# A change to a kernel

A Trainium2 kernel in Tile. Each change is traced through the code before it is run; then its result is given, and at the end why.

## The inputs

From the reference program:

~~~python
D_MODEL = 1024
BATCH = 1
SEQ = 128
DEPTH = 1
DEC_BATCH = 1
DEC_SEQ = 1024
PAST_LEN = 128
GRID_W = 64
HEAD_DIM = 64
ATTN_WIDTH = D_MODEL // 2
N_Q_HEADS = ATTN_WIDTH // HEAD_DIM
N_KV_HEADS = N_Q_HEADS // 4
KV_GROUP = N_Q_HEADS // N_KV_HEADS
AXIS_DIM = HEAD_DIM // 2
ROPE_THETA = 10000.0
ATTN_SCALE = HEAD_DIM ** -0.5
Q_BLOCK = 128
MLSTM_WIDTH = D_MODEL - ATTN_WIDTH
MLSTM_HEADS = 4
MLSTM_DK = MLSTM_WIDTH // MLSTM_HEADS
MLSTM_DV = MLSTM_DK
CHUNK = 128
D_FF = -(-8 * D_MODEL // (3 * 256)) * 256
EPS = 1e-6
F32 = jnp.float32
SPLIT_WIDTHS = [N_Q_HEADS * HEAD_DIM, N_KV_HEADS * HEAD_DIM, N_KV_HEADS * HEAD_DIM,
                MLSTM_WIDTH, MLSTM_WIDTH, MLSTM_WIDTH, MLSTM_WIDTH, 4 * MLSTM_HEADS]
N_IN = sum(SPLIT_WIDTHS)
SPLIT_POINTS = [int(v) for v in np.cumsum(SPLIT_WIDTHS)[:-1]]
kernel_name = 'hybrid_gqa_mlstm_diffusion_step'
_drawn_inputs = setup_inputs
def setup_inputs(seed: int = 0) -> dict:
    key = jax.random.key(seed)
    ks = jax.random.split(key, 24)
    nrm = lambda k, shape, s=1.0: jax.random.normal(k, shape, F32) * s
    base_gate = jnp.array([0.0, 1.0, 0.0, 1.0], F32)[:, None] * jnp.linspace(3.0, 6.0, MLSTM_HEADS, dtype=F32)[None, :]
    return {
        'x_prompt': nrm(ks[0], (BATCH, SEQ, D_MODEL)),
        'x_sample': nrm(ks[1], (DEC_BATCH, DEC_SEQ, D_MODEL)),
        'cache_k': nrm(ks[2], (DEC_BATCH, DEPTH, PAST_LEN, N_KV_HEADS, HEAD_DIM)),
        'cache_v': nrm(ks[3], (DEC_BATCH, DEPTH, PAST_LEN, N_KV_HEADS, HEAD_DIM)),
        'state_C': nrm(ks[4], (DEC_BATCH, DEPTH, 2, MLSTM_HEADS, MLSTM_DK, MLSTM_DV), 0.1),
        'state_n': nrm(ks[5], (DEC_BATCH, DEPTH, 2, MLSTM_HEADS, MLSTM_DK), 0.1),
        'state_m': nrm(ks[6], (DEC_BATCH, DEPTH, 2, MLSTM_HEADS), 0.5),
        'c': nrm(ks[7], (DEC_BATCH, D_MODEL)),
        'c_ctx': nrm(ks[8], (D_MODEL,)),
        'w_ada': nrm(ks[9], (DEPTH, D_MODEL, 6 * D_MODEL), 0.5 * D_MODEL ** -0.5),
        'b_ada': nrm(ks[10], (DEPTH, 6 * D_MODEL), 0.02),
        'norm1_w': 1.0 + nrm(ks[11], (DEPTH, D_MODEL), 0.05),
        'w_in': nrm(ks[12], (DEPTH, D_MODEL, N_IN), D_MODEL ** -0.5),
        'gate_bias': base_gate + nrm(ks[13], (DEPTH, 4, MLSTM_HEADS), 0.1),
        'q_norm_w': 1.0 + nrm(ks[14], (DEPTH, HEAD_DIM), 0.05),
        'k_norm_w': 1.0 + nrm(ks[15], (DEPTH, HEAD_DIM), 0.05),
        'mlstm_norm_w': 1.0 + nrm(ks[16], (DEPTH, MLSTM_WIDTH), 0.05),
        'w_out': nrm(ks[17], (DEPTH, D_MODEL, D_MODEL), D_MODEL ** -0.5),
        'norm2_w': 1.0 + nrm(ks[18], (DEPTH, D_MODEL), 0.05),
        'w_gu': nrm(ks[19], (DEPTH, D_MODEL, 2 * D_FF), D_MODEL ** -0.5),
        'w_down': nrm(ks[20], (DEPTH, D_FF, D_MODEL), D_FF ** -0.5),
        'final_norm_w': 1.0 + nrm(ks[21], (D_MODEL,), 0.05),
    }
def setup_inputs(seed=0):
    import zlib
    import numpy as np
    out = dict(_drawn_inputs(seed))
    spreads = {}
    factors = {'cache_k': 8.0,
     'cache_v': 8.0,
     'state_C': 8.0,
     'state_n': 8.0,
     'state_m': 8.0,
     'q_norm_w': 8.0,
     'mlstm_norm_w': 8.0,
     'norm2_w': 3.832}
    for name, (base, spread) in spreads.items():
        noise = np.random.default_rng([zlib.crc32(name.encode()), seed]).standard_normal(out[name].shape)
        drawn = base * np.exp(spread * noise) if base else spread * noise
        out[name] = __import__('jax').numpy.asarray(drawn.astype(out[name].dtype))
    for name, factor in factors.items():
        out[name] = (out[name] * factor).astype(out[name].dtype)
    return out
~~~

## The kernel

This version passes the check below. Parts that the changes do not touch are left out, as marked.

~~~python
import math
from contextlib import ExitStack, nullcontext
import concourse.bass as bass
import concourse.tile as tile
from concourse import mybir
from concourse._compat import with_exitstack
F32 = mybir.dt.float32
F32R = mybir.dt.float32r
F16 = mybir.dt.float16
BF16 = mybir.dt.bfloat16
I32 = mybir.dt.int32
AF = mybir.ActivationFunctionType
ALU = mybir.AluOpType
AX = mybir.AxisListType
PSUM = bass.MemoryType.PSUM
DRAM = bass.MemoryType.DRAM
P = 128
D = 1024
KD = D // P
NB = 9
NBL = 8
TOK = NB * P
NQ = 8
NKV = 2
HD = 64
NH = 4
N_IN = 2832
D_FF = 2816
NF = D_FF // P
EPS = 1e-6
CB = 3
# ... lines 32 to 38 stand in the diff
PAIRS = [(0, 1), (2, 3), (4,), (5, 6), (7, 8)]
NG = 3
CSB = 20
SINGLES = [(b,) for b in range(NB)]
DOWNWARD = [(0,)] + [(b,) for b in range(NB - 1, 0, -1)]
@with_exitstack
def hybrid_step(ctx: ExitStack, tc: tile.TileContext, I: dict, O: dict):
    nc = tc.nc
    mm = nc.tensor.matmul
    act = nc.scalar.activation
    dve = nc.vector
    pool = nc.gpsimd
    dma = nc.sync.dma_start
# ... lines 52 to 54 left out
    def nm(s):
        uid[0] += 1
        return f"{s}_{uid[0]}"
    def weave(main, side, n_main, n_side):
        due = 0.0
        for units in main:
            due += n_side / n_main * (units or 1)
            while due >= 1.0:
                next(side, None)
                due -= 1.0
    def emit(gen):
        for _ in gen:
            pass
# ... lines 68 to 83 left out
    w_down = I["w_down"][0]
    cp = ctx.enter_context(tc.tile_pool(name="cp", bufs=1, reuse_waits="tile"))
    rowp = ctx.enter_context(tc.tile_pool(name="rowp", bufs=1, reuse_waits="tile"))
    wp = ctx.enter_context(tc.tile_pool(name="wpi", bufs=1, reuse_waits="tile"))
    drp = ctx.enter_context(tc.tile_pool(name="drp", bufs=1, space=DRAM, reuse_waits="tile"))
    es_b = ExitStack()
    psum = {"mm": es_b.enter_context(tc.tile_pool(name="pB", bufs=4, space=PSUM, reuse_waits="tile"))}
    turn_of = [0]
    def bank():
        turn_of[0] += 1
        at = psum["mm"] if "mm1" not in psum or turn_of[0] % 4 else psum["mm1"]
        return at.tile([P, 512], F32, name=nm("mm"), tag="mm")
    q_d = [drp.tile([P, 512], F32, name=f"q_d{b}") for b in range(NB)]
    hm_d = [drp.tile([P, NH, CT] if c else [CT, 512], F32, name=f"hm_d{c}") for c in range(NCH)]
    g_d = drp.tile([2, 2, D], F32, name="g_d")
    o_d = [drp.tile([P, 512], F32, name=f"o_d{i}") for i in range(2 * CB)]
    x1_d = [drp.tile([P, D], F32, name=f"x1_d{i}") for i in range(CB)]
# ... lines 101 to 104 left out
    def bc(ap, axis, shape):
        return ap.unsqueeze(axis).to_broadcast(shape)
    def rsqrt(tp, ss, n, inv, cap=16, plus=EPS):
        v = tp.tile([P, cap], F32, name=nm("rv"), tag="rv", bufs=2)[:, :n]
        y = tp.tile([P, cap], F32, name=nm("ry"), tag="ry", bufs=2)[:, :n]
        t = tp.tile([P, cap], F32, name=nm("rt"), tag="rt", bufs=2)[:, :n]
        h = tp.tile([P, cap], I32, name=nm("rh"), tag="rh", bufs=2)[:, :n]
        dve.tensor_scalar(out=v, in0=ss, scalar1=inv, scalar2=plus, op0=ALU.mult, op1=ALU.add)
        dve.tensor_scalar(out=h, in0=v.bitcast(I32), scalar1=1, scalar2=None, op0=ALU.logical_shift_right)
        dve.tensor_scalar(out=y.bitcast(I32), in0=h, scalar1=-1, scalar2=0x5F3759DF, op0=ALU.mult, op1=ALU.add)
# ... lines 115 to 119 left out
    def sub(out, full, hi, eng):
        (dve if eng == "dve" else pool).tensor_tensor(out=out, in0=full, in1=hi, op=ALU.subtract)
    loaded = {"n": 0}
    homes = {}
    raw_tags = ["iraw1"]
    piece_tags = ["wl", "ipair1", "ipair0", "wq", "iraw0"]
    def raw_tile():
        loaded["raw"] = (loaded.get("raw", -1) + 1) % (2 * len(raw_tags))
        return wp.tile([P, 1024], F32, name=nm("raw"), tag=raw_tags[loaded["raw"] // 2], bufs=2)
    def load_piece(srcs, shape, raw=None, own=None, tally=None):
        a, b = shape
        n = a * b
        def view(t):
            return t[:, :n].rearrange("p (a b) -> p a b", b=b)
        raw = raw_tile() if raw is None else raw
        if not own:
            loaded["n"] = (loaded["n"] + 1) % len(piece_tags)
            tag = piece_tags[loaded["n"]]
            at = homes.get(tag, wp)
            own = [at.tile([P, 1024], F32R, name=nm(t), tag=tag, bufs=2) for t in ("whi", "wlo")]
        hi, lo = own
        for part, ap_ in srcs:
            loaded["piece"] = dma(part(view(raw)), ap_).ins
        nc.scalar.copy(hi[:, :n], raw[:, :n])
# ... lines 144 to 150 stand in the diff
    def behind(key):
        return tc.issue_after(loaded[key]) if key in loaded else nullcontext()
    def powers(v, n):
        v = v[0:n]
        dve.tensor_scalar(out=v[:, 0:1], in0=v[:, 0:1], scalar1=2.0 ** -16, scalar2=None, op0=ALU.max)
# ... lines 156 to 166 stand in the diff
        mm(ps[:, 0:2], one, v[:, 2:4], start=True, stop=True)
        dve.tensor_copy(out, ps[:, 0:2])
        yield
    class Scaled:
        def __init__(self, srcs, shape, raws=None):
            self.srcs, self.shape, self.raws = srcs, shape, raws
        def ready(self):
            a, b = self.shape
            n = self.n = a * b
            raws = self.raws or [wp.tile([P, 1024], F32, name=nm("iraw"), tag=f"iraw{j // 2}", bufs=2) for j, _ in enumerate(self.srcs)]
            self.raws = raws
            for raw, src in zip(raws, self.srcs):
                for part, ap_ in src:
                    dma(part(raw[:, :n].rearrange("p (a b) -> p a b", b=b)), ap_)
            yield
            t = gp.tile([P, 20], F32, name=nm("isc"), tag="isc", bufs=3)
            for j, raw in enumerate(raws):
                for i in range(2):
                    with behind("evac"):
                        act(jkw[:, 0 : n // 2], raw[:, i * n // 2 : (i + 1) * n // 2], AF.Abs, accum_out=t[:, 12 + 2 * j + i : 13 + 2 * j + i])
                yield
            dve.tensor_reduce(out=t[:, 4:5], in_=t[:, 12:20], axis=AX.X, op=ALU.max)
            yield from power_scale(gp, one1, t[:, 4:5], t[:, 6:8])
            self.t, self.scale = t, t[:, 6:7]
# ... lines 191 to 196 left out
        def pairs(self, dve_every=2):
            out = []
            n, b = self.n, self.shape[1]
            for j, raw in enumerate(self.raws):
                w = wp.tile([P, 2, 1024], F16, name=nm("ipair"), tag=f"ipair{j // 2}", bufs=2)
                hi, lo = w[:, 0, :n], w[:, 1, :n]
                if j % dve_every == 0:
                    act(hi, raw[:, :n], AF.Copy, scale=self.scale)
                    dve.scalar_tensor_tensor(out=lo, in0=raw[:, :n], scalar=self.scale, in1=hi, op0=ALU.mult, op1=ALU.subtract)
                else:
                    act(raw[:, :n], raw[:, :n], AF.Copy, scale=self.scale)
                    nc.scalar.copy(hi, raw[:, :n])
                    sub(lo, raw[:, :n], hi, "dve")
                out.append(tuple(v.rearrange("p (a b) -> p a b", b=b) for v in (hi, lo)))
            return out
        def part(self, tiles, cs):
            b = self.shape[1]
            for j, (raw, w) in enumerate(zip(self.raws, tiles)):
                hi, lo, v = (t.rearrange("p (a b) -> p a b", b=b)[:, :, cs] for t in (w[:, 0], w[:, 1], raw))
                if j % 2 == 0 or cs.start == 0:
                    act(hi, v, AF.Copy, scale=self.scale)
                    dve.scalar_tensor_tensor(out=lo, in0=v, scalar=self.scale, in1=hi, op0=ALU.mult, op1=ALU.subtract)
                else:
                    act(v, v, AF.Copy, scale=self.scale)
                    nc.scalar.copy(hi, v)
                    sub(lo, v, hi, "dve")
# ... lines 223 to 237 left out
    hTp = es1.enter_context(tc.tile_pool(name="hTp", bufs=1, reuse_waits="tile"))
# ... lines 239 to 254 left out
    p0 = es0.enter_context(tc.tile_pool(name="p0", bufs=1, reuse_waits="tile"))
# ... lines 256 to 265 left out
    x3 = [p0.tile([P, CB, D], F32, name=f"x3_{c}") for c in range(NCH)]
# ... lines 267 to 275 left out
    next(kvg_steps)
    ada_w = [[awp.tile([P, D], F32, name=f"aw0_{n}_{k}") for k in range(KD)] for n in range(2)]
    for n, j, w in ((0, 0, D), (1, 0, 512), (1, 1, 512)):
        for k in range(KD):
            dma(ada_w[n][k][:, j * w : (j + 1) * w], w_ada[k * P : (k + 1) * P, n * D + j * w : n * D + (j + 1) * w])
    for b in range(2 * CB, NB):
        load_x(b)
    ps = bank()
# ... lines 284 to 286 left out
    ps = bank()
# ... lines 288 to 292 left out
    act(thc, cT, AF.Tanh, scale=0.5)
# ... lines 294 to 307 left out
    dve.tensor_reduce(out=strip_sel, in_=ident.rearrange("p (s x) -> p x s", s=4)[:, 0:2, :], axis=AX.X, op=ALU.add)
    def modulation(out, n, j, ps):
        o = out[:, 4 * j : 4 * j + 4, :]
        c = n * KD + 4 * j
        loaded["cols"] = dve.tensor_tensor(out=o, in0=ps[:, 0:8].rearrange("p (k c) -> p k c", c=2), in1=bc(bcol[:, c : c + 4], 2, [P, 4, 2]), op=ALU.add).ins
# ... lines 313 to 315 left out
    def strip_products(ps, k, silp, rows, turn=0):
        s = (k + turn) % 4
        mm(ps[32 * s : 32 * s + 32, :], silp[:, k, :], rows, start=(k < 4), stop=(k >= 4), tile_position=(0, 32 * s))
    def cols_from_strips(out, n, j, part, new):
        ps = new()
# ... lines 321 to 323 left out
    def normalise(c):
        ssx = p0.tile([P, CB], F32, name=f"ssx{c}")
        for i in range(CB):
            jk = p0.tile([P, D], BF16, name=nm("jk"), tag="jk", bufs=2)
            act(jk, x3[c][:, i], AF.Square, accum_out=ssx[:, i : i + 1])
        rs = rsqrt(p0, ssx, CB, 1.0 / D)
        for i in range(CB):
            dve.tensor_scalar(out=x3[c][:, i], in0=x3[c][:, i], scalar1=rs[:, i : i + 1], scalar2=None, op0=ALU.mult)
    def turn(c):
        for i in range(CB):
            x = x3[c][:, i]
            pss = []
            for half in range(2):
# ... lines 337 to 340 left out
                pss.append(ps)
# ... lines 342 to 346 left out
    emit(kvg_steps)
# ... lines 348 to 362 left out
    hT = [(hTp if c < 2 else rowp).tile([P, 2, KD, CT], F16, name=f"hT{c}", tag=f"hT{c}" if c < 2 else "b4") for c in range(NCH)]
    hTh, hTl = [t[:, 0] for t in hT], [t[:, 1] for t in hT]
    with hot(300):
        dve.tensor_reduce(out=hs2, in_=shift1, axis=AX.XY, op=ALU.max, apply_absolute_value=True)
        dve.tensor_reduce(out=hbd, in_=scale1, axis=AX.XY, op=ALU.max, apply_absolute_value=True)
        dve.scalar_tensor_tensor(out=hbd, in0=hbd, scalar=float(D) ** 0.5, in1=hs2, op0=ALU.mult, op1=ALU.add)
        emit(power_scale(gp, one1, hbd, hsc[:, 2:4]))
# ... lines 370 to 381 left out
    def ada_rest(ns, silp, new_a4, new_part, new_row, early=2, whole=False, store=dma):
        def rows_of(n, j, q, half):
            a4 = new_a4()
            lo = n * D + j * 512 + q * 256
            dma(a4, w_ada[half * 512 : half * 512 + 512, lo : lo + 256].rearrange("(k p) n -> p k n", p=P))
# ... lines 387 to 389 left out
        for u, (n, j, q, half) in enumerate(units):
            if u + early < len(units):
                ahead.append(rows_of(*units[u + early]))
# ... lines 393 to 408 left out
            lo = n * D + j * 512
            row = new_row()
            dma(row, I["b_ada"][0:1, lo : lo + 512].to_broadcast([2, 512]))
# ... lines 412 to 428 left out
    groups_in = [Scaled([[(full_view, rows_of(j)[:, :, 0:512])] for j in range(4)], (2, 512))] + [head_group(h) for h in range(NH)]
    steps = groups_in[0].ready()
    next(steps)
    def linear_tok(pieces, c0, n, evac, groups=PAIRS, new=bankA):
        for grp in groups:
            banks = [new() for _ in grp]
            for k in range(KD):
                wh, wl = pieces[k // 2]
                for ps, b in zip(banks, grp):
                    c, i = divmod(b, CB)
                    sl = slice(i * P, (i + 1) * P)
                    ah, al = hTh[c][:, k, sl], hTl[c][:, k, sl]
                    mm(ps[:, :n], ah, wh[:, k % 2, c0 : c0 + n], start=(k == 0), stop=False)
# ... lines 442 to 446 left out
    def evac_kvg(b, ps):
# ... lines 448 to 450 left out
        for t in range(2):
            g4, b4 = (v.rearrange("p (d t h) -> p d t h", d=2, t=2)[:, :, t] for v in (ps[:, 256:272], gbias))
            dve.scalar_tensor_tensor(out=Gv[:, :, t, 4 * b : 4 * b + 4], in0=g4, scalar=kvg.inv, in1=b4, op0=ALU.mult, op1=ALU.add)
    def features(c):
        v = x3[c].rearrange("p b (k x) -> p k b x", k=KD)
        hh, hl = (t[c].rearrange("p k (b x) -> p k b x", b=CB) for t in (hTh, hTl))
# ... lines 457 to 481 left out
    mlp = es1.enter_context(tc.tile_pool(name="mlp", bufs=1, reuse_waits="tile"))
    mwh = mlp.tile([P, 512], F32, name="mwh")
    for tag, shape, bufs, dt in (("hm", [P, NB, P], 2, F32), ("ssh", [P, NB], 2, F32), ("nu", [P, 2, P + 1], 4, F32), ("it", [P, 2, P + 1], 3, F32),
                                 ("dn", [P, 2], 3, F32), ("jkh", [P, P], 1, BF16), ("sd", [P, 2, P], 4, F32), ("dt", [P, 2, P], 4, F32),
                                 ("so", [P, P], 9, F32), ("va", [P, P + 1], 9, F32), ("kT", [P, P], 9, F32), ("th", [P, P], 1, F32),
                                 ("kt", [P, P], 2, F32), ("wv", [P, 2, P + 1], 2, F32), ("c0f", [P, P + 1], 2, F32), ("c0b", [P, P + 1], 2, F32),
                                 ("cs", [P, P + 1], CSB, F32), ("qTm", [P, NCH * CT], 2, F32)):
        mlp.tile(shape, dt, name=f"lay_{tag}", tag=tag, bufs=bufs)
    def gate_work(mlp):
        def g1(name, dt=F32, rows=P):
            return mlp.tile([P, P + 1], dt, name=name, tag="cs", bufs=CSB)[0:rows, 0:P]
        one = g1("one")
# ... lines 494 to 505 left out
        ps = bank()
# ... lines 507 to 514 left out
        act(ga, ga, AF.Exp, scale=-1.0)
        dve.tensor_scalar(out=gb_, in0=ga, scalar1=1.0, scalar2=None, op0=ALU.add)
        act(gc, gb_, AF.Ln)
        act(gd, gc, AF.Exp, scale=-1.0)
# ... lines 519 to 536 left out
        ps = bank()
# ... lines 538 to 572 left out
        ps = bank()
# ... lines 574 to 599 left out
        ps = bank()
# ... lines 601 to 604 left out
    def norm_rope(qp, cc, ss, x, nb, nh, w, rb):
# ... lines 606 to 618 left out
        t2 = qp.tile([P, 1024], F32, name=nm("nr1"), tag="nr0", bufs=1)[:, 0 : n * HD].rearrange("p (b h d) -> p b h d", b=nb, d=HD)
# ... lines 620 to 644 left out
        ps = bank()
# ... lines 646 to 654 left out
        ps = bank()
# ... lines 656 to 659 left out
        held = {}
# ... lines 661 to 683 left out
    def head_project(h, st):
        along = 1 if h == NH - 1 else 0
        w = groups_in[h + 1]
        pieces = [tuple(v.rearrange("p (a b) -> p a b", b=4 * P) for v in (t[:, 0], t[:, 1])) for t in head_w]
# ... lines 688 to 741 left out
        def q_group(cs):
            banks = [bankA() for _ in cs]
            for k in range(KD):
                wh, wl = pieces[k // 2]
# ... lines 746 to 766 left out
    def head_mlstm(h, st):
# ... lines 768 to 770 left out
            dve.scalar_tensor_tensor(out=st["raw"][b], in0=states[d, b], scalar=decb[:, col : col + 1], in1=st["raw"][b],
                                     op0=ALU.mult, op1=ALU.add)
# ... lines 773 to 806 left out
        for b in range(NB):
# ... lines 808 to 840 left out
            jk = mlp.tile([P, P], BF16, name=nm("jkh"), tag="jkh", bufs=1)
# ... lines 842 to 868 left out
    qp = es_r.enter_context(tc.tile_pool(name="qp", bufs=1, side="right", reuse_waits="tile"))
# ... lines 870 to 888 left out
    def key_stacks():
        for grp in ((0, 1, 2, 3), (4, 5, 6, 7), (8, 9)):
# ... lines 891 to 895 left out
            for kv in range(NKV):
# ... lines 897 to 899 left out
                hi = kst[kv][own, 0, cs]
# ... lines 901 to 937 left out
    ap2 = es_att.enter_context(tc.tile_pool(name="ap2", bufs=1, side="right", reuse_waits="tile"))
    es_ps = ExitStack()
    psum["S"] = es_ps.enter_context(tc.tile_pool(name="pS", bufs=1, space=PSUM, reuse_waits="tile"))
    es_d = ExitStack()
    for name, bufs in (("mm", 3), ("wi", 2)):
        psum[name] = (es_ps if name == "mm" else es_d).enter_context(tc.tile_pool(name="p" + name, bufs=bufs, space=PSUM, reuse_waits="tile"))
    def attention(c, oT, done, ha=200, hv=200, spill=None):
        late = []
        for i in range(CB):
            b = c * CB + i
            nk = 1 if b == 0 else NB
            with hot(ha):
# ... lines 950 to 952 left out
                flat = qr.rearrange("p h d -> p (h d)")
# ... lines 954 to 964 left out
            for h in range(NQ):
# ... lines 966 to 980 left out
                    S = psum["S"].tile([P, 3, 512], F32, name=nm("S"), tag="S")
# ... lines 982 to 998 left out
                if h % 2 == 1:
                    def values(phT=phT, plT=plT, kv=kv, nk=nk, b=b, i=i, j=h // 2):
                        if j == 0:
                            oT.append(new_oT() if spill is None else ap2.tile([P, 4, P], F32, name=nm("oS"), tag="oS", bufs=1))
# ... lines 1003 to 1045 left out
    nt2 = [3]
    def t2():
        return ft.tile([P, 512], F32, name=nm("t2"), tag="t2", bufs=nt2[0])
    def add_gated(x1, ps, g, n, eng=dve):
        cs = slice(n * 512, (n + 1) * 512)
        t = t2()
        dve.tensor_tensor(out=t, in0=ps, in1=g, op=ALU.mult)
        eng.tensor_tensor(out=x1[:, cs], in0=x1[:, cs], in1=t, op=ALU.add)
    def three_blocks(lhs, pieces, nk, done):
        for grp in ((0,), (1, 2)):
            banks = [bank() for _ in grp]
            for k in range(nk):
                wh, wl = pieces[k // 2]
                for ps, i in zip(banks, grp):
                    ah, al = lhs(k, i)
                    mm(ps, ah, wh[:, k % 2, :], start=(k == 0), stop=False)
                    mm(ps, ah, wl[:, k % 2, :], start=False, stop=False)
                    mm(ps, al, wh[:, k % 2, :], start=False, stop=(k == nk - 1))
# ... lines 1064 to 1067 left out
    def out_pieces(half, n, raw=None):
        pieces = []
        for j in range(2):
            r0 = half * 512 + 2 * j * P
            rows = w_out[r0 : r0 + 2 * P, n * 512 : (n + 1) * 512].rearrange("(a p) n -> p a n", p=P)
            pieces.append(load_piece([(full_view, rows)], (2, 512), raw=raw))
        return pieces
    def out_gates():
        gs = []
        for n in range(2):
            gl = xg.tile([P, 512], F32, name=nm("gl"), tag=("gl", "gx")[n], bufs=1)
            dma(gl, g_d[0, 1:2, n * 512 : (n + 1) * 512].to_broadcast([P, 512]))
            gs.append(gl)
        return gs
    def row_pair(row):
        gs = []
        for n in range(2):
            gl = xe.tile([P, 512], F32, name=nm("hmr"), tag="hmr", bufs=2)
            dma(gl, row[n * 512 : (n + 1) * 512].rearrange("(o n) -> o n", o=1).to_broadcast([P, 512]))
            gs.append(gl)
        return gs
    def out_block(ws, n, th, tl):
        ps = bank()
        for k in range(4):
            wh = ws[n][k // 2][0]
            mm(ps, th[:, k], wh[:, k % 2, :], start=(k == 0), stop=False)
        for k in range(4):
            mm(ps, th[:, k], ws[n][k // 2][1][:, k % 2, :], start=False, stop=False)
        for k in range(4):
            loaded["pe"] = mm(ps, tl[:, k], ws[n][k // 2][0][:, k % 2, :], start=False, stop=(k == 3)).ins
        return ps
    def prefill(cur, nxt):
        x1s = cur["x1"], nxt["x1"]
        cur["rs"] = []
        def load_hm(b):
            if b >= NB:
                return None
            hm = xe.tile([P, 512], F32, name=nm("hmr"), tag="hmr", bufs=2)
            if b < CB:
                loaded["hm"] = dma(hm, hm_d[0][b * P : (b + 1) * P, :]).ins
            else:
                r = dma(hm.rearrange("p (h n) -> p h n", n=P), hm_d[b // CB][:, :, b % CB * P : (b % CB + 1) * P])
                if b == CB:
                    loaded["hm"] = r.ins
# ... lines 1112 to 1116 left out
        ws = [ws_first]
        gs = out_gates()
        gx_all = xe.tile([P, D], F32, name="gx_all", tag="mx", bufs=3)
        gate = loaded["gate"] = dma(gx_all, g_d[0, 0:1, :].to_broadcast([P, D])).ins
        ws.append(out_pieces(1, 1))
        cur["gate"] = loaded["piece"]
        gx = [gx_all[:, n * 512 : (n + 1) * 512] for n in range(2)]
        mixed = {}
        def mix(b):
            t = xe.tile([P, NQ, P], F32R, name=nm("mx"), tag="mx", bufs=3)
# ... lines 1127 to 1134 left out
            with tc.issue_after(gate):
                hms.append(load_hm(b + 2))
        def half(b, n):
            c, i = divmod(b, CB)
            cs = slice(n * 512, (n + 1) * 512)
            ps = out_block(ws, n, *mixed[b])
            g = gx[n] if b == 0 else gs[n]
            if c < 2:
                add_gated(x1s[c][i], ps, g, n, pool)
            else:
                xt = t2()
                dma(xt, xrow(b)[:, cs])
                t = t2()
# ... lines 1148 to 1182 left out
    def attn_out_first(oT, ready):
        x1 = rowp.tile([P, CB, D], F32, name="x1a", tag="b4")
        gt = hTp.tile([P, 6, 512], F32, name="gta", tag="hT1")
        mx = hTp.tile([P, CB, NQ, P], F32R, name="mxa", tag="hT0")
        ip = [wp.tile([P, 1024], F32, name=nm("ip"), tag=f"ipair{i // 2}", bufs=2) for i in range(4)]
        ir = [wp.tile([P, 1024], F32R, name=nm("ir"), tag=f"iraw{i // 2}", bufs=2) for i in range(4)]
# ... lines 1189 to 1196 left out
        def out():
            for n in range(2):
                cs = slice(n * 512, (n + 1) * 512)
                ws = []
                for j in range(2):
                    rows = w_out[2 * j * P : (2 * j + 2) * P, cs].rearrange("(a p) n -> p a n", p=P)
                    with tc.issue_after(sts[-1]["act"].ins), tc.issue_after(sts[-1]["dve"].ins), behind("dt"), behind("sd"):
                        ws.append(load_piece([(full_view, rows)], (2, 512), raw=raws[j], own=(his[j], los[j])))
# ... lines 1205 to 1207 left out
                for i in range(CB):
                    while i not in ready:
                        yield
                    th, tl = mx[:, i, 0:4], mx[:, i, 4:8]
# ... lines 1212 to 1216 left out
                    ps = out_block([ws], 0, th, tl)
# ... lines 1218 to 1222 left out
        def ahead():
            rows = mlp.tile([P, NCH * CT], F32, name="hmra", tag="qTm", bufs=2)
            hms = [rows[:, b * 512 : (b + 1) * 512] for b in range(2)]
# ... lines 1226 to 1229 left out
    def attn_out(a, oT, row, home, spilled=None):
        gs = row_pair(row)
        x1, parts = a["x1"], []
        for i in range(CB):
            th, tl = home(i)
            parts.append((th, tl))
# ... lines 1236 to 1242 left out
        for n in range(2):
            with nullcontext() if spilled else tc.issue_after(loaded["turned"]):
                ws = out_pieces(0, n)
            for i, (th, tl) in enumerate(parts):
                ps = out_block([ws], 0, th, tl)
                with hot(200):
                    add_gated(x1[i], ps, gs[n], n)
# ... lines 1250 to 1253 left out
    def stats(rows):
        s1 = fp.tile([P, CB], F32, name=nm("s1"), tag="s1", bufs=3)
        for i, x in enumerate(rows):
            jk = ft.tile([P, D], BF16, name=nm("jk"), tag="t2", bufs=nt2[0])
            act(jk, x, AF.Square, accum_out=s1[:, i : i + 1])
        r = rsqrt(fp, s1[:, 0 : len(rows)], len(rows), 1.0 / D, CB)
        return [r[:, i : i + 1] for i in range(len(rows))]
    def norm2(c, a, i):
        x1 = a["x1"][i]
        if "h2" not in a:
            a["h2"] = a_tiles()
        th, tl = a["h2"]
# ... lines 1266 to 1268 left out
        for half in range(2):
            with hot(800):
                y = t2()
                act(y, x1[:, half * 512 : (half + 1) * 512], AF.Copy, scale=r)
# ... lines 1273 to 1276 left out
                for j in range(4):
                    k = half * 4 + j
                    if j == 0 and c == 0:
                        act(full[:, j, :], ps[:, j * P : (j + 1) * P], AF.Identity, scale=scale2[:, k, cnd : cnd + 1], bias=shift2[:, k, cnd : cnd + 1])
# ... lines 1281 to 1289 left out
    def products(ps, wh, wl, th, tl):
        for k in range(KD):
            mm(ps, wh[:, k, :], th[:, k, :], start=(k == 0), stop=False)
            mm(ps, wh[:, k, :], tl[:, k, :], start=False, stop=False)
            mm(ps, wl[:, k, :], th[:, k, :], start=False, stop=(k == KD - 1))
    def gate_up(a, f0, nf):
        th, tl = a["h2"]
        acts = a["act"] = []
        for f in range(f0, f0 + nf):
            if True:
                pg, pu = bank(), bank()
                for off, ps in ((0, pg), (D_FF, pu)):
                    src = w_gu[f + (NF if off else 0)].rearrange("p (k n) -> p k n", k=KD)
                    wh, wl = load_piece([(full_view, src)], (KD, P), tally=2 * f + (off > 0))
                    products(ps[:, 0:CT], wh, wl, th, tl)
                    yield 6
                parts = [(slice(0, CT), pg[:, 0:CT], pu[:, 0:CT])]
            tn = fp.tile([P, CT], F32, name=nm("tn"), tag="tn", bufs=2)
            for cs, g, u in parts:
                act(tn[:, cs], g, AF.Tanh, scale=0.5)
                dve.scalar_tensor_tensor(out=tn[:, cs], in0=tn[:, cs], scalar=1.0, in1=u, op0=ALU.add, op1=ALU.mult)
                dve.tensor_tensor(out=tn[:, cs], in0=tn[:, cs], in1=g, op=ALU.mult)
            hl = hlp.tile([P, 2, CT], F32R, name=nm("hl"), tag="hl", bufs=5)
            ah, al = hl[:, 0], hl[:, 1]
            nc.scalar.copy(ah, tn)
            sub(al, tn, ah.bitcast(F32), "pool")
            acts.append((ah, al))
    def down(c, a, f0, nf, n):
        g = gate_bc(1, n)
        acts = a["act"]
        pieces = []
        for j in range(0, nf, 2):
            m = min(2, nf - j)
            rows = w_down[(f0 + j) * P : (f0 + j + m) * P, n * 512 : (n + 1) * 512].rearrange("(a p) n -> p a n", p=P)
            pieces.append(load_piece([(full_view, rows)], (m, 512)))
        yield from three_blocks(
            lambda k, i: (acts[k][0][:, i * P : (i + 1) * P], acts[k][1][:, i * P : (i + 1) * P]),
            pieces, nf, lambda i, ps: add_gated(a["x1"][i], ps, g(c * CB + i), n))
    def finish(c, a):
        x1 = a["x1"]
        fw = []
        for n in range(2):
            fw.append(xg.tile([P, 512], F32, name=nm("fw"), tag=("gl", "gx")[n], bufs=1))
            dma(fw[n], I["final_norm_w"][n * 512 : (n + 1) * 512].rearrange("(o n) -> o n", o=1).to_broadcast([P, 512]))
        rs = stats(x1)
        for i in range(CB):
            r = rs[i]
            for n in range(2):
                v = x1[i][:, n * 512 : (n + 1) * 512]
                dve.scalar_tensor_tensor(out=v, in0=v, scalar=r, in1=fw[n], op0=ALU.mult, op1=ALU.mult)
            dma(yrow(c * CB + i), x1[i])
            yield
# ... lines 1342 to 1359 stand in the diff
        F = a4p.tile([P, KD, P], F32, name=nm("F"), tag="A4", bufs=7)
        wide = psum["S"].tile([P, 3, 512], F32, name=nm("S"), tag="S") if i % 2 == 0 else None
        for half in range(2):
            with hot(600):
                y = t2()
                act(y, x1[:, half * 512 : (half + 1) * 512], AF.Copy, scale=r)
                ps = wide[:, half] if i % 2 == 0 else psum["po"].tile([P, 512], F32, name=nm("po"), tag="po")
                for j in range(4):
                    transpose(ps[:, j * P : (j + 1) * P], y[:, j * P : (j + 1) * P])
                for j in range(4):
                    k = half * 4 + j
                    s, t = mods6[:, k, 0:1], mods6[:, k, 1:2]
                    if j == 0:
                        act(F[:, k], ps[:, j * P : (j + 1) * P], AF.Identity, scale=s, bias=t)
# ... lines 1374 to 1376 left out
        for half, b in ((0, B11), (1, B21)) if c == 1 else ((1, B22),):
            v = F[:, half * 4 : half * 4 + 4]
            with hot(600):
                nc.scalar.copy(Bt[:, b, 0, :, at], v)
                sub(Bt[:, b, 1, :, at], v, Bt[:, b, 0, :, at], "dve")
            yield
        if c == 1:
            firsts.append(F)
# ... lines 1385 to 1387 left out
        with hot(600):
            dve.tensor_tensor(out=T[:, T1], in0=first[:, 0:4], in1=F[:, 0:4], op=ALU.subtract)
            dve.tensor_tensor(out=T[:, T2], in0=F[:, 4:8], in1=T[:, T1], op=ALU.add)
            dve.tensor_tensor(out=T[:, T3], in0=F[:, 0:4], in1=F[:, 4:8], op=ALU.subtract)
            dve.tensor_tensor(out=T[:, T4], in0=first[:, 4:8], in1=T[:, T2], op=ALU.subtract)
        yield
        for j in (0, 2):
            with hot(600):
                nc.scalar.copy(Bt[:, j : j + 2, 0, :, at], T[:, j : j + 2])
                sub(Bt[:, j : j + 2, 1, :, at], T[:, j : j + 2], Bt[:, j : j + 2, 0, :, at], "dve")
            yield
    def weights6(f):
        raws = []
        for off in (0, D_FF):
            raw = raw_tile()
            dma(raw.rearrange("p (k n) -> p k n", k=KD), w_gu[f + (NF if off else 0)].rearrange("p (k n) -> p k n", k=KD))
            raws.append(raw)
        g, u = (raw.rearrange("p (a n) -> p a n", a=2) for raw in raws)
        S = sp.tile([P, 4, 512], F32, name=nm("S"), tag="S", bufs=1)
# ... lines 1407 to 1411 left out
        for names, v in (((A11, A12), g), ((S2, S4), S[:, 2:4]), ((S3, S1), S[:, 0:2]), ((A22,), u[:, 1:2])):
            n = len(names)
            t = a4p.tile([P, 2, 2, 512], F16, name=nm("A"), tag="A4", bufs=7)
            act(t[:, 0:n, 0], v, AF.Copy, scale=six[:, 2:3])
            dve.scalar_tensor_tensor(out=t[:, 0:n, 1], in0=v, scalar=six[:, 2:3], in1=t[:, 0:n, 0], op0=ALU.mult, op1=ALU.subtract)
# ... lines 1417 to 1419 left out
    def pair6(f, Bt, acts):
        ops = weights6(f) if f > 0 else first_ops
        a, b, c, d = (bank()[:, 0:CT] for _ in range(4))
        def product(n, ps, first):
            (wh, wl), bt = ops[PRODUCTS[n][0]], Bt[:, PRODUCTS[n][1]]
            for k in range(4):
                mm(ps, wh[:, k], bt[:, 0, k], start=first and k == 0, stop=False, skip_group_check=True)
                mm(ps, wh[:, k], bt[:, 1, k], start=False, stop=False, skip_group_check=True)
                mm(ps, wl[:, k], bt[:, 0, k], start=False, stop=k == 3, skip_group_check=True)
        def u(tag, bufs=1):
            return up.tile([P, CT], F32, name=nm(tag), tag=tag, bufs=bufs)
        product(0, a, True)
        p1 = u("p1", 2)
        nc.scalar.copy(p1, a)
        yield
        product(1, b, True)
        u2 = u("u2", 2)
        dve.tensor_tensor(out=u2, in0=b, in1=p1, op=ALU.subtract)
# ... lines 1438 to 1441 left out
        u3 = u("u3")
        dve.tensor_tensor(out=u3, in0=c, in1=u2, op=ALU.add)
        c22 = u("c22")
        dve.tensor_tensor(out=c22, in0=u3, in1=d, op=ALU.subtract)
        yield
        product(4, a, False)
        tn = up.tile([P, 2, CT], F32, name=nm("tn"), tag="tn", bufs=2)
        act(tn[:, 0], a, AF.Tanh, scale=six[:, 5:6])
        yield
        product(5, d, False)
        gb = u("gb")
        dve.tensor_tensor(out=gb, in0=d, in1=u2, op=ALU.subtract)
        act(tn[:, 1], gb, AF.Tanh, scale=six[:, 5:6])
        dve.scalar_tensor_tensor(out=tn[:, 1], in0=tn[:, 1], scalar=1.0, in1=c22, op0=ALU.add, op1=ALU.mult)
        dve.tensor_tensor(out=tn[:, 1], in0=tn[:, 1], in1=gb, op=ALU.mult)
        yield
        product(6, c, False)
        c21 = u("c21")
        dve.tensor_tensor(out=c21, in0=c, in1=u2, op=ALU.add)
        dve.scalar_tensor_tensor(out=tn[:, 0], in0=tn[:, 0], scalar=1.0, in1=c21, op0=ALU.add, op1=ALU.mult)
# ... lines 1462 to 1493 stand in the diff
            for i in range(2 * CB):
                ps = bank()
                down_block6(ps, pieces, acts, i)
                add_gated(x1[i], ps, gs[n], n)
                yield
    def last_rsqrt(st):
        q = up.tile([P, 4], F32, name=nm("lq"), tag="lq", bufs=2)
        act(q[:, 0:1], st[:, 1:2], AF.Sqrt, scale=1.0 / D, bias=st[:, 2:3])
        dve.tensor_scalar(out=q[:, 1:2], in0=st[:, 1:2], scalar1=1.0 / D, scalar2=st[:, 2:3], op0=ALU.mult, op1=ALU.add)
        dve.reciprocal(q[:, 0:1], q[:, 0:1])
        dve.tensor_tensor(out=q[:, 2:3], in0=q[:, 0:1], in1=q[:, 0:1], op=ALU.mult)
        dve.scalar_tensor_tensor(out=q[:, 2:3], in0=q[:, 2:3], scalar=-0.5, in1=q[:, 1:2], op0=ALU.mult, op1=ALU.mult)
# ... lines 1506 to 1508 left out
    def down_last(x1, acts, f0, nf, gs):
        fw = a4p.tile([P, D], F32, name="fw", tag="A4", bufs=7)
        dma(fw, I["final_norm_w"].rearrange("(o n) -> o n", o=1).to_broadcast([P, D]))
        ws = [down_pieces6(f0, nf, n) for n in range(2)]
        for i in range(2 * CB):
            st = up.tile([P, 4], F32, name=nm("st"), tag="st", bufs=4)
            for n in range(2):
                ps = bank()
                down_block6(ps, ws[n], acts, i)
                add_gated(x1[i], ps, gs[n], n)
                v = x1[i][:, n * 512 : (n + 1) * 512]
                jk = ft.tile([P, D], BF16, name=nm("jk"), tag="t2", bufs=nt2[0])
                act(jk[:, 0:512], v, AF.Square, accum_out=st[:, n : n + 1])
                if n == 0:
                    dve.tensor_scalar(out=st[:, 2:3], in0=st[:, 0:1], scalar1=1.0 / D, scalar2=EPS, op0=ALU.mult, op1=ALU.add)
                    dve.tensor_tensor(out=v, in0=v, in1=fw[:, 0:512], op=ALU.mult)
            r = last_rsqrt(st)
            lo, hi = x1[i][:, 0:512], x1[i][:, 512:1024]
            act(lo, lo, AF.Copy, scale=r)
            dve.scalar_tensor_tensor(out=hi, in0=hi, scalar=r, in1=fw[:, 512:1024], op0=ALU.mult, op1=ALU.mult)
            nc.scalar.dma_start(yrow(CB + i)[:, 0:512], lo)
            dma(yrow(CB + i)[:, 512:1024], hi)
# ... lines 1531 to 1537 left out
    for h in range(1, NH):
# ... lines 1539 to 1541 left out
        emit(scan)
    scan = sts[NH - 1]["scan"]
    ps = bank()
# ... lines 1545 to 1549 left out
    while len(done) < CB:
        next(att)
    weave(scan, beside((ada, 0.8), (first, 0.55)), 37, 37)
    emit(first)
    emit(ada)
    emit(scan)
    ws_first, hms_first = ahead()
    es1.close()
    es_d.close()
    for name, bufs in (("mm1", 1), ("po", 1)):
        psum[name] = es_ps.enter_context(tc.tile_pool(name="q" + name, bufs=bufs, space=PSUM, reuse_waits="tile"))
    homes["wq"] = ctx.enter_context(tc.tile_pool(name="wq", bufs=1, reuse_waits="tile"))
    xe = ctx.enter_context(tc.tile_pool(name="xe", bufs=1, reuse_waits="tile"))
    xg = ctx.enter_context(tc.tile_pool(name="xg", bufs=1, reuse_waits="tile"))
# ... lines 1564 to 1571 stand in the diff
    es_f = ExitStack()
    h0p = es_f.enter_context(tc.tile_pool(name="h0p", bufs=1, reuse_waits="tile"))
    for tag in ("b2", "b3"):
        h0p.tile([P, KD, CT], F32R, name=f"lay_{tag}", tag=tag)
    ft = es_f.enter_context(tc.tile_pool(name="ft", bufs=1, reuse_waits="tile"))
    for tag, bufs in (("t2", 3),):
        ft.tile([P, 512], F32, name=f"lay_{tag}", tag=tag, bufs=bufs)
    fp = es_f.enter_context(tc.tile_pool(name="fp", bufs=1, reuse_waits="tile"))
    cur, nxt = {}, {}
    cur["x1"], nxt["x1"] = x1_first, new_x1(1)
    due = 0.0
    for _ in prefill(cur, nxt):
        due += 0.35
        while due >= 1.0:
            with tc.issue_after(cur["gate"]), tc.issue_after(loaded["gate"]), tc.issue_after(loaded["hm"]), tc.issue_after(loaded["pe"]):
                next(att, None)
            due -= 1.0
    hlp = es_f.enter_context(tc.tile_pool(name="hlp", bufs=1, reuse_waits="tile"))
    def groups(c, a, lst):
        for f0, nf in lst:
            yield from gate_up(a, f0, nf)
            yield from down(c, a, f0, nf, 0)
            yield from down(c, a, f0, nf, 1)
    far = {}
    def mixing(tp, tag, bufs):
        t = tp.tile([P, NQ, P], F32R, name=nm("mx"), tag=tag, bufs=bufs)
        return t[:, 0:4], t[:, 4:8]
    def attention_side():
        yield from six_scales()
        yield from attn_out(nxt, o1, g_d[0, 1], lambda i: mixing(xe, "mx", 3), o_d[0:CB])
# ... lines 1602 to 1604 left out
    with tc.issue_after(loaded["gate"]):
        for _ in range(4):
            next(main)
    side = attention_side()
    weave(main, side, 18 * sum(nf for _, nf in GROUPS[:NG]) - 24, 39)
    emit(side)
# ... lines 1611 to 1613 left out
    a4p = es_6.enter_context(tc.tile_pool(name="a4p", bufs=1, side="right", reuse_waits="tile"))
    sp = es_6.enter_context(tc.tile_pool(name="sp", bufs=1, side="right", reuse_waits="tile"))
    Bt = btp.tile([P, 7, 2, 4, CT], F16, name="Bt")
# ... lines 1617 to 1620 left out
        for i, units in enumerate(down(0, cur, *GROUPS[-1], 0)):
            if i == 3:
                weight_scale()
            yield units
    main = chain(groups(0, cur, GROUPS[NG:-1]), gate_up(cur, *GROUPS[-1]), scaled_down())
    weave(main, chain([None] * 6, feats), 18 * sum(nf for _, nf in GROUPS[NG:-1]) + 15 * GROUPS[-1][1], 48)
    emit(feats)
    main = down(0, cur, *GROUPS[-1], 1)
    next(main)
    first_ops = weights6(0)
    emit(main)
    es_f.close()
    es_ps.close()
# ... lines 1634 to 1640 stand in the diff
    fp = ctx.enter_context(tc.tile_pool(name="fp6", bufs=1, reuse_waits="tile"))
    raw_tags.append(piece_tags.pop())
# ... lines 1643 to 1654 stand in the diff
            down_last(x6, acts, f0, nf, gs6)
    es_6.close()
TC_OPTS = dict(schedule_with_timeline_sim=True)
_INS = ["x_prompt", "x_sample", "cache_k", "cache_v", "state_C", "state_n", "state_m", "c", "c_ctx",
        "w_ada", "b_ada", "norm1_w", "w_in", "gate_bias", "q_norm_w", "k_norm_w", "mlstm_norm_w",
        "w_out", "norm2_w", "w_gu", "w_down", "final_norm_w"]
_OUTS = [("y_prompt", (1, 128, 1024)), ("y_sample", (1, 1024, 1024)), ("new_cache_k", (1, 1, 128, 2, 64)),
         ("new_cache_v", (1, 1, 128, 2, 64)), ("new_state_C", (1, 1, 2, 4, 128, 128)),
         ("new_state_n", (1, 1, 2, 4, 128)), ("new_state_m", (1, 1, 2, 4))]
def _constants():
    import numpy as np
    f = np.float32
# ... lines 1667 to 1673 left out
    for ids in (t // grid, t % grid):
        ang = ids.astype(f)[:, None] * inv
        cos.append(np.concatenate([np.cos(ang), np.cos(ang)], 1))
        sin.append(np.concatenate([-np.sin(ang), np.sin(ang)], 1))
# ... lines 1678 to 1681 left out
def kernel(**inputs):
# ... lines 1683 to 1692 left out
    host["w_gu"] = host["w_gu"].reshape(1, KD, P, 2 * NF, P).transpose(0, 3, 2, 1, 4).reshape(1, 2 * NF, P, D)
# ... lines 1694 to 1703 left out
~~~

## The check

Each version is built for the chip and then run in the instruction-level simulator with its race detector on. The run must end, and the outputs must be finite and agree with the reference within bounds. A version can fail by a data race, a semaphore race, a deadlock, NaN or inf, wrong values, a read of memory that it has not written, or a refusal by the build. The simulator fills memory that was never written with NaN and refuses most reads of bytes that still belong to an earlier tile. Tile gives a tile its slot at its first write; tiles of one tag take their slots in the order in which the code first writes them, while other ready work may be reordered; a deadlock over slots is found when the kernel is built.

## Change 1, to the kernel above

~~~diff
--- before.py
+++ after.py
@@ -32,7 +32,8 @@
 NCH = NB // CB
 CT = CB * P
 GROUPS = [(0, 4), (4, 4), (8, 4), (12, 5), (17, 5)]
-SIX = [(0, 4), (4, 4), (8, 4), (12, 4), (16, 3), (19, 3)]
+SIX = [(0, 6), (6, 6), (12, 6), (18, 4)]
+DOWN_C = 2.0 ** -46
 T1, T2, T3, T4, B22, B11, B21 = range(7)
 A11, A12, S3, S1, S2, S4, A22 = range(7)
 PRODUCTS = ((A11, B11), (S2, T2), (S1, T1), (S3, T3), (A12, B21), (S4, B22), (A22, T4))
@@ -144,7 +145,7 @@
         sub(lo[:, :n], raw[:, :n], hi[:, :n].bitcast(F32), "dve")
         if tally is not None:
             jk = ft.tile([P, D], BF16, name=nm("jk"), tag="t2", bufs=nt2[0])
-            act(jk[:, :n], hi[:, :n].bitcast(F32), AF.Abs, accum_out=wsum[:, tally : tally + 1])
+            act(jk[:, :n], hi[:, :n].bitcast(F32), AF.Square, accum_out=wsum[:, tally : tally + 1])
         return view(hi), view(lo)
     full_view = lambda v: v
     norms = []
@@ -156,11 +157,14 @@
         dve.tensor_scalar(out=v[:, 1:2].bitcast(I32), in0=v[:, 0:1].bitcast(I32), scalar1=0x7F800000, scalar2=None, op0=ALU.bitwise_and)
         dve.tensor_scalar(out=v[:, 2:3].bitcast(I32), in0=v[:, 1:2].bitcast(I32), scalar1=-1, scalar2=266 * 2 ** 23, op0=ALU.mult, op1=ALU.add)
         dve.tensor_scalar(out=v[:, 3:4], in0=v[:, 1:2], scalar1=2.0 ** -12, scalar2=None, op0=ALU.mult)
-    def power_scale(tp, one, bound, out):
+    def power_scale(tp, one, bound, out, squares=False):
         ps = bank()
         transpose(ps[0:1, 0:P], bound)
         v = tp.tile([1, 4], F32, name=nm("pv"), tag="pv", bufs=2)
         dve.tensor_reduce(out=v[:, 0:1], in_=ps[0:1, 0:P], axis=AX.X, op=ALU.max)
+        if squares:
+            dve.tensor_scalar(out=v[:, 1:2].bitcast(I32), in0=v[:, 0:1].bitcast(I32), scalar1=1, scalar2=None, op0=ALU.logical_shift_right)
+            dve.tensor_scalar(out=v[:, 0:1].bitcast(I32), in0=v[:, 1:2].bitcast(I32), scalar1=1, scalar2=0x1FC00000, op0=ALU.mult, op1=ALU.add)
         powers(v, 1)
         yield
         ps = bank()
@@ -1342,18 +1346,34 @@
     def six_scales():
         dve.tensor_reduce(out=six[:, 6:7], in_=shift2[:, :, 1], axis=AX.X, op=ALU.max, apply_absolute_value=True)
         dve.tensor_reduce(out=six[:, 7:8], in_=scale2[:, :, 1], axis=AX.X, op=ALU.max, apply_absolute_value=True)
-        dve.scalar_tensor_tensor(out=six[:, 7:8], in0=six[:, 7:8], scalar=float(D) ** 0.5, in1=six[:, 6:7], op0=ALU.mult, op1=ALU.add)
+        dve.tensor_scalar(out=six[:, 7:8], in0=six[:, 7:8], scalar1=six[:, 6:7], scalar2=float(D) ** 0.5, op0=ALU.add, op1=ALU.mult)
         yield
         yield from power_scale(fp, ones, six[:, 7:8], six[:, 0:2])
         for t, src in ((0, scale2), (1, shift2)):
             dve.tensor_scalar(out=mods6[:, :, t], in0=src[:, :, 1], scalar1=six[:, 0:1], scalar2=None, op0=ALU.mult)
         yield
     def weight_scale():
-        dve.tensor_reduce(out=six[:, 7:8], in_=wsum, axis=AX.X, op=ALU.max)
-        emit(power_scale(fp, ones, six[:, 7:8], six[:, 2:4]))
+        dve.tensor_reduce(out=six[:, 7:8], in_=wsum[:, 0 : 2 * NF], axis=AX.X, op=ALU.max)
+        emit(power_scale(fp, ones, six[:, 7:8], six[:, 2:4], squares=True))
         dve.tensor_tensor(out=six[:, 4:5], in0=six[:, 1:2], in1=six[:, 3:4], op=ALU.mult)
         dve.tensor_tensor(out=six[:, 6:7], in0=six[:, 4:5], in1=six[:, 4:5], op=ALU.mult)
         dve.tensor_scalar(out=six[:, 5:6], in0=six[:, 4:5], scalar1=0.5, scalar2=None, op0=ALU.mult)
+    def down_tally(j):
+        loaded["n"] = (loaded["n"] + 1) % len(piece_tags)
+        tag = piece_tags[loaded["n"]]
+        raw = homes.get(tag, wp).tile([P, D], F32, name=nm("whi"), tag=tag, bufs=2)
+        dma(raw, w_down[j * P : (j + 1) * P, :])
+        jk = ft.tile([P, D], BF16, name=nm("jk"), tag="t2", bufs=nt2[0])
+        act(jk, raw, AF.Abs, accum_out=wsum[:, 2 * NF + j : 2 * NF + j + 1])
+    def tallies():
+        for j in range(NF):
+            down_tally(j)
+            yield
+    def down_scale():
+        n = NF
+        dve.tensor_reduce(out=six[:, 7:8], in_=wsum[:, 2 * NF : 2 * NF + n], axis=AX.X, op=ALU.max)
+        emit(power_scale(up, ones, six[:, 7:8], six[:, 8:10]))
+        dve.scalar_tensor_tensor(out=six[:, 10:11], in0=six[:, 6:7], scalar=1.0 / DOWN_C, in1=six[:, 9:10], op0=ALU.mult, op1=ALU.mult)
     def features6(a, c, i, Bt, firsts):
         x1, r = a["x1"][i], a["rs"][i]
         at = slice(i * P, (i + 1) * P)
@@ -1462,32 +1482,47 @@
         dve.tensor_tensor(out=tn[:, 0], in0=tn[:, 0], in1=a, op=ALU.mult)
         hl = new_hl(f)
         flat = tn.rearrange("p a n -> p (a n)")
-        act(hl[:, 0], flat, AF.Copy, scale=six[:, 6:7])
-        dve.scalar_tensor_tensor(out=hl[:, 1], in0=flat, scalar=six[:, 6:7], in1=hl[:, 0].bitcast(F32), op0=ALU.mult, op1=ALU.subtract)
+        act(hl[:, 0], flat, AF.Copy, scale=DOWN_C)
+        h2 = up.tile([P, 2 * CT], F32, name=nm("h2"), tag="h2", bufs=1)
+        act(h2, hl[:, 0], AF.Copy, scale=2.0 ** 11)
+        dve.scalar_tensor_tensor(out=hl[:, 1], in0=flat, scalar=DOWN_C * 2.0 ** 11, in1=h2, op0=ALU.mult, op1=ALU.subtract)
         acts.append(hl)
         yield
     late_hl = {}
     def new_hl(f):
-        if f % 6 < 4:
-            return up.tile([P, 2, 2 * CT], F32R, name=nm("hl"), tag="hl", bufs=4)
+        if f % 11 < 7:
+            return up.tile([P, 2, 2 * CT], F16, name=nm("hl"), tag="hl", bufs=7)
         if "t" not in late_hl:
-            late_hl["t"] = rowp.tile([P, 2, 2, 2 * CT], F32R, name="hl_late", tag="b4")
-        return late_hl["t"][:, f % 6 - 4]
+            late_hl["t"] = rowp.tile([P, 4, 2, 2 * CT], F16, name="hl_late", tag="b4")
+        return late_hl["t"][:, f % 11 - 7]
     def down_pieces6(f0, nf, n):
         pieces = []
         for j in range(0, nf, 2):
             m = min(2, nf - j)
             rows = w_down[(f0 + j) * P : (f0 + j + m) * P, n * 512 : (n + 1) * 512].rearrange("(a p) n -> p a n", p=P)
-            pieces.append(load_piece([(full_view, rows)], (m, 512)))
+            pieces.append(half_piece(rows, m))
         return pieces
+    def half_piece(rows, m):
+        raw = raw_tile()
+        n = m * 512
+        loaded["n"] = (loaded["n"] + 1) % len(piece_tags)
+        tag = piece_tags[loaded["n"]]
+        at = homes.get(tag, wp)
+        hi, lo = [at.tile([P, 2, 1024], F16, name=nm(t), tag=tag, bufs=2) for t in ("whi", "wlo")]
+        dma(raw[:, :n].rearrange("p (a b) -> p a b", b=512), rows)
+        act(hi[:, 0, :n], raw[:, :n], AF.Copy, scale=six[:, 8:9])
+        dve.scalar_tensor_tensor(out=lo[:, 0, :n], in0=raw[:, :n], scalar=six[:, 8:9], in1=hi[:, 0, :n], op0=ALU.mult, op1=ALU.subtract)
+        act(hi[:, 1, :n], hi[:, 0, :n], AF.Copy, scale=2.0 ** -11)
+        return hi, lo
     def down_block6(ps, pieces, acts, i):
         nf = len(acts)
         sl = slice(i * P, (i + 1) * P)
         for k, hl in enumerate(acts):
             wh, wl = pieces[k // 2]
-            mm(ps, hl[:, 0, sl], wh[:, k % 2, :], start=(k == 0), stop=False)
-            mm(ps, hl[:, 0, sl], wl[:, k % 2, :], start=False, stop=False)
-            mm(ps, hl[:, 1, sl], wh[:, k % 2, :], start=False, stop=(k == nf - 1))
+            ws = slice(k % 2 * 512, k % 2 * 512 + 512)
+            mm(ps, hl[:, 0, sl], wh[:, 0, ws], start=(k == 0), stop=False)
+            mm(ps, hl[:, 0, sl], wl[:, 0, ws], start=False, stop=False)
+            mm(ps, hl[:, 1, sl], wh[:, 1, ws], start=False, stop=(k == nf - 1))
     def down6(x1, acts, f0, nf, gs):
         for n in range(2):
             pieces = down_pieces6(f0, nf, n)
@@ -1564,8 +1599,8 @@
     homes["wl"] = ctx.enter_context(tc.tile_pool(name="wl", bufs=1, reuse_waits="tile"))
     x1p = ctx.enter_context(tc.tile_pool(name="x1p", bufs=1, reuse_waits="tile"))
     sx = ctx.enter_context(tc.tile_pool(name="sx", bufs=1, reuse_waits="tile"))
-    six = sx.tile([P, 8], F32, name="six")
-    wsum = sx.tile([P, 2 * NF], F32, name="wsum")
+    six = sx.tile([P, 12], F32, name="six")
+    wsum = sx.tile([P, 4 * NF], F32, name="wsum")
     mods6 = sx.tile([P, KD, 2], F32, name="mods6")
     ones = sx.tile([1, P], F32, name="ones")
     dve.memset(ones, 1.0)
@@ -1634,7 +1669,7 @@
     del psum["mm1"], psum["po"]
     psum["mm"] = ctx.enter_context(tc.tile_pool(name="p8", bufs=8, space=PSUM, reuse_waits="tile"))
     up = ctx.enter_context(tc.tile_pool(name="up", bufs=1, reuse_waits="tile"))
-    for tag, n, bufs in (("p1", CT, 2), ("u2", CT, 2), ("u3", CT, 1), ("c22", CT, 1), ("c21", CT, 1), ("gb", CT, 1), ("tn", 2 * CT, 2), ("hl", 4 * CT, 4)):
+    for tag, n, bufs in (("p1", CT, 2), ("u2", CT, 2), ("u3", CT, 1), ("c22", CT, 1), ("c21", CT, 1), ("gb", CT, 1), ("tn", 2 * CT, 2), ("hl", 2 * CT, 7), ("h2", 2 * CT, 1)):
         up.tile([P, n], F32, name=f"lay_{tag}", tag=tag, bufs=bufs)
     nt2[0] = 4
     ft = ctx.enter_context(tc.tile_pool(name="ft6", bufs=1, reuse_waits="tile"))
@@ -1643,12 +1678,19 @@
     x6 = nxt["x1"] + far["x1"]
     gs6 = row_pair(g_d[1, 1])
     done6 = finish(0, cur)
+    to_tally = tallies()
     for f0, nf in SIX:
         acts = []
         for f in range(f0, f0 + nf):
             for _ in pair6(f, Bt, acts):
                 if f > 0:
                     next(done6, None)
+                next(to_tally, None)
+        if f0 == 0:
+            emit(to_tally)
+            down_scale()
+            for g in gs6:
+                act(g, g, AF.Copy, scale=six[:, 10:11])
         if (f0, nf) != SIX[-1]:
             emit(down6(x6, acts, f0, nf, gs6))
         else:
~~~

### Trace

1. Inventory, in the diff's order.
 - `SIX` becomes four groups; `DOWN_C = 2.0 ** -46` is added.
 - The `tally` in `load_piece` accumulates `AF.Square` into `wsum` instead of `AF.Abs`.
 - `power_scale` gains a `squares` branch on `v[:, 0:2]`.
 - `six_scales` changes its bound. `weight_scale` reads `wsum[:, 0:44]` with `squares=True`.
 - `down_tally`, `tallies` and `down_scale` are new: piece tags, `t2`, `wsum[:, 44:66]`, `six[:, 7:11]`, tag `pv` in `up`.
 - `pair6` makes F16 `hl`, with a new tile `h2`. `new_hl` uses 7 slots plus 4 slices of `b4`.
 - `half_piece` and `down_block6` use F16 weights. `six` grows to 12 columns, `wsum` to 88. The `up` layout and the main loop change.

2. Do the groups cover all f? (0,6), (6,6), (12,6), (18,4) cover 0..21, which is NF = 22. Every nf is even, so every piece has m = 2. `SIX[-1]` is (18,4) and goes to `down_last`.

3. `hl` slots. f = 0..6 take slots 0..6 of tag `hl`. f = 7..10 take slices 0..3 of `late_hl["t"]`. f = 11 gives 11 % 11 = 0, so it is the eighth `hl` tile and wants slot 0, last read by the down products of group (0,6), emitted before it. f = 12..17 want slots 1..6; slots 1..5 held f = 1..5 and slot 6 held f = 6, all from finished groups. f = 18..21 give 7..10, rewriting slices whose readers are group (6,6)'s products. No slot is wanted while a later-emitted reader of the same group holds it, so no cycle forms. The late tile's first write moves to f = 7. Tag `b4` may still hold `x1a`, which `finish(0, cur)` reads through `done6`; its three yields are consumed during f = 1, before f = 7. This closes.

4. Bytes. The old `hl` was 4*384*4 = 6144 B times 4 = 24576. The new is 3072 times 7 = 21504, plus `h2` at 768*4 = 3072, again 24576. The actual tile `[P, 2, 768]` F16 is 3072 B and fits its slot. The late tile was 2*2*768*4 = 12288 and is now 4*2*768*2 = 12288. `six` adds 16 B, `wsum` adds 176 B, and `pv` in `up` adds two small slots. The whole total cannot be formed; the growth is a few hundred bytes at most.

5. Piece tags. After `raw_tags.append(piece_tags.pop())` the piece tags are `wl`, `ipair1`, `ipair0`, `wq`, each with 2 slots. `half_piece` takes two `[P, 2, 1024]` F16 tiles, 4096 B each, the size of the former `[P, 1024]` tiles. `down6` needs 3 pieces per n. Does `down_last` exceed the supply? It holds 2 n times 2 pieces = 4 pieces on four consecutive, distinct tags: 8 tiles in 8 slots. It fits exactly. `raw` is read only while making each piece, so it recycles.

6. Tallies. `down_tally(0)` writes `raw` by `dma` from `w_down[0:128, :]`, the `act` reads it, and column 44 is written; the last trip, j = 21, uses rows 2688:2816 and column 65, under 88. One tile per visit leaves a tag's ring at odd parity on some tags; each tile's only reader is its own `act`, so the next user just waits for it. Seven yields or so for each of six f exceed 22, and `emit(to_tally)` drains anyway. `weights6` uses raw tags and `A4`, not piece tags. `jk` is 2048 B in a `t2` slot of 2048 B. `ft` is by then the `ft6` pool.

7. Is every scale column written before it is read? `six[:, 8:10]` comes from `power_scale(up, ones, ...)` in `down_scale`, called when f0 == 0 before the first `down6`. `six[:, 6:7]` comes from `weight_scale` and nothing printed rewrites it. `six[:, 10:11]` is written before `act(g, g, AF.Copy, scale=six[:, 10:11])`. `gs6` is used only by `down6` and `down_last`, and is scaled once. The two banks that `power_scale` takes come from 8, with no open group.

8. The square-root step. Halving the bits and adding 0x1FC00000 halves the unbiased exponent correctly. For 1.15, 0x3F933333 becomes 0x1FC99999, then about 0x3F899999 = 1.075, against a true root of 1.072. For odd exponents, (1.5 + m/2)^2 minus 2(1 + m) is (1 - m)^2/4, never negative, so up to rounding the result is an upper bound. The multiply-add runs in fp32 (the Trainium skill's Vector page says integers are exact only below 2^24), losing only low bits; only the exponent is kept afterwards. The shift is a separate instruction from the arithmetic.

9. `powers` gives scale 2^(12-e) and inverse 2^(e-12). Does `w_gu` overflow F16? Row sums of squares are near 1, at most about 1.2, so e = 0 and the scale is 4096. The largest entry, about 0.16, becomes 655; sums of four stay far below 65504. All 44 tally columns are emitted by `gate_up` before `scaled_down` calls `weight_scale`. The reduce stops at column 44, so it reads no unwritten column.

10. The feature bound is (max scale + max shift) times 32. It is no smaller than the former one, so no single feature grows past 2^13. With `norm2_w` near 3.8 the bound is about 2^8, scale about 2^4. Then S is about 2^16 and `flat` carries S^2, about 2^32. The tensor_scalar has one `[P, 1]` scalar and one immediate, both fp32.

11. Does 2^-46 lose or overflow the activations? g and u have spread near 4, so (1 + tanh)*u*g is tens, at most about a thousand. Times 2^32 * 2^-46 = 2^-14, that is about 1e-3 typical and 0.06 at most. That is F16 normal. An element that becomes subnormal leaves a residual up to 2^-25; multiplied by 2^11 it is 2^-14, which the low part holds with spacing 2^-24, an error near 2^-36 against 2^-10. Precision holds if F16 subnormals are kept, on which the Trainium skill does not say; flushing the low parts alone would cost little.

12. Algebra of the products. `h2` = hi * 2^11 and low = flat*C*2^11 - h2, both exact power-of-two factors. `hi[:, 1]` = weight high * 2^-11. The sum is C*S^2*s_d*(hi*wh + hi*wl + lo*wh), as intended. The factor `six[:, 10:11]` = S^-2 * 2^46 / s_d cancels all three. The gate multiplies it in `add_gated`, for both halves.

13. `w_down` tally: row absolute sums near 15.4, e = 3 (or 4 if a row passed 16), scale about 2^9; entries are 10 typical and about 50 at most. The low part near 2e-3 is normal, and `hi[:, 1]` near 5e-3 is also normal. Both matmul operands are F16. `ws` spans 0:512 or 512:1024 of the n = 1024 columns written. Stop falls on k = nf - 1.

14. Weighing. The slot rotation, the bytes, the scale cancellation and the F16 ranges all close. The riskiest new access is the reuse of `hl` slot 0 at f = 11, closed by `f % 11 < 7` with 7 buffers and the earlier emission of `down6`. What remains open is small SBUF growth against an unseen total and subnormal treatment. The forecast is a pass.

Verdict before the run: it passes the check (chance of passing: 83 in 100).

### Result

The version passed the check.

## Why change 1 passed

A near version deadlocked:

~~~text
DeadlockException: Deadlock detected!
Tile h2_2267_11497 (needed by I-11498, InstActivation from kernel.py::1480) is waiting for a slot of tag 'mx' of pool 'xe' (bufs=3); all of that tag's slots are held by x1_1679_8411, x1_1680_8412, x1_1681_8413.
Tile tn_2316_11777 (needed by I-11778, InstActivation from kernel.py::1462) is waiting for a slot of tag 'tn' of pool 'up' (bufs=2); all of that tag's slots are held by tn_2263_11460, tn_2293_11629.
Tile c22_2335_11896 (needed by I-11897, InstTensorTensor from kernel.py::1458) is waiting for a slot of tag 'c22' of pool 'up' (bufs=1); all of that tag's slots are held by c22_2315_11763.
[cut]
~~~

From that version to this one (the hunks that bear on the fault; 7 others are left out):

~~~diff
--- before.py
+++ after.py
@@ -1477,5 +1484,5 @@
         flat = tn.rearrange("p a n -> p (a n)")
         act(hl[:, 0], flat, AF.Copy, scale=DOWN_C)
-        h2 = xe.tile([P, D], F32, name=nm("h2"), tag="mx", bufs=3)[:, 0 : 2 * CT]
+        h2 = up.tile([P, 2 * CT], F32, name=nm("h2"), tag="h2", bufs=1)
         act(h2, hl[:, 0], AF.Copy, scale=2.0 ** 11)
         dve.scalar_tensor_tensor(out=hl[:, 1], in0=flat, scalar=DOWN_C * 2.0 ** 11, in1=h2, op0=ALU.mult, op1=ALU.subtract)
@@ -1663,5 +1670,5 @@
     psum["mm"] = ctx.enter_context(tc.tile_pool(name="p8", bufs=8, space=PSUM, reuse_waits="tile"))
     up = ctx.enter_context(tc.tile_pool(name="up", bufs=1, reuse_waits="tile"))
-    for tag, n, bufs in (("p1", CT, 2), ("u2", CT, 2), ("u3", CT, 1), ("c22", CT, 1), ("c21", CT, 1), ("gb", CT, 1), ("tn", 2 * CT, 2), ("hl", 2 * CT, 8)):
+    for tag, n, bufs in (("p1", CT, 2), ("u2", CT, 2), ("u3", CT, 1), ("c22", CT, 1), ("c21", CT, 1), ("gb", CT, 1), ("tn", 2 * CT, 2), ("hl", 2 * CT, 7), ("h2", 2 * CT, 1)):
         up.tile([P, n], F32, name=f"lay_{tag}", tag=tag, bufs=bufs)
     nt2[0] = 4
~~~

The place where this version could most easily have hung is the new scratch tile `h2`, needed once per `pair6`. In the near version it was `xe.tile([P, D], F32, name=nm("h2"), tag="mx", bufs=3)[:, 0 : 2 * CT]`.

The message says all three `mx` slots were held by x1_1679_8411, x1_1680_8412 and x1_1681_8413. By their name these are likely residual rows in `x6`. Such rows are read and written by `add_gated` in every group, and their last readers are the stores in `down_last`. Those come after all the `pair6` calls and depend on the `hl` tiles that are made from `h2`, so `h2` could never get a slot.

The other waits printed fit this: `hl[:, 1]` reads both `flat` and `h2`, so `tn` is not released, and later pairs pile up on `tn` and `c22`.

Here the line is `h2 = up.tile([P, 2 * CT], F32, name=nm("h2"), tag="h2", bufs=1)`, with `("h2", 2 * CT, 1)` in the layout. Only short-lived tiles use that tag. The single slot's readers are the `scalar_tensor_tensor` of the same pair, so the next pair merely waits. Dropping one `hl` buffer pays for it: 7 * 3072 + 3072 = 24576 B.

The deciding rule, from the message and the stated Tile behaviour: a tile waits for a slot of its tag, and holders whose last reader is emitted later and depends on the waiting tile's write never free it.

The trace in hindsight. The forecast was right. Steps 3 to 5 decided it: slot rotation, bytes and piece tags all recount. Step 4 counted `h2` only as bytes; no step asked who else holds its tag, and the last step named `hl` slot 0 as the riskiest access.

Step 13 is false in "scale about 2^9; entries are 10 typical and about 50 at most". Row absolute sums have mean 15.4 and spread about 0.36, so among 2816 rows the largest is about 16.7. Then e = 4, the scale is 2^8, and entries are about 5 typical and 25 at most, still well inside F16.

Step 6's "Seven yields or so" rested partly on left-out lines, though `emit(to_tally)` covers it. The pass settles the open SBUF total, and subnormal treatment in the simulator only; the chip was not run.

To carry over. When a change adds a per-iteration scratch tile, list which tiles already hold its pool tag and where their last readers are emitted. A tag filled by rows that live to the end of the kernel cannot lend a slot, however well the bytes fit.
